# A change to a kernel

A Trainium2 kernel in raw Bass. Each change is traced through the code before it is run; then its result is given, and at the end why.

## The inputs

From the reference program:

~~~python
D_MODEL = 1024
BATCH = 1
SEQ = 512
DEPTH = 2
N_Q_HEADS = 8
N_KV_HEADS = 2
HEAD_DIM = 64
Q_GROUP = N_Q_HEADS // N_KV_HEADS
WINDOW = 128
BLOCK = 128
ROPE_THETA = 500000.0
ROT_DIM = HEAD_DIM // 4
ATTN_WIDTH = N_Q_HEADS * HEAD_DIM
KV_WIDTH = N_KV_HEADS * HEAD_DIM
NEG_INF = -1e30
CONV_WIDTH = D_MODEL // 2
CONV_K = 3
SSM_WIDTH = D_MODEL // 2
SSM_GROUP = 16
SSM_GROUPS = SSM_WIDTH // SSM_GROUP
SSM_STATE = 64
DT_MIN = 1e-3
DT_MAX = 1e-1
N_BRANCH = 3
GATE_WIDTH = N_BRANCH * D_MODEL
FFN_HIDDEN = -(-8 * D_MODEL // (3 * 256)) * 256
NORM_EPS = 1e-6
IN_SIZES = (ATTN_WIDTH, KV_WIDTH, KV_WIDTH, CONV_WIDTH, CONV_WIDTH, CONV_WIDTH, SSM_WIDTH, GATE_WIDTH)
IN_COLS = sum(IN_SIZES)
IN_SPLITS = tuple(int(v) for v in np.cumsum(IN_SIZES)[:-1])
DEPTH_2 = 1
V_DIM = 2 * HEAD_DIM
N_HEADS = D_MODEL // V_DIM
D_QK = 2 * N_HEADS * HEAD_DIM
D_V = N_HEADS * V_DIM
D_CONV = D_MODEL
CONV_WIDTH_2 = 31
D_FF = 4 * D_MODEL
N_BRANCH_2 = 2
N_MOD = 6
Q_BLOCK = 128
def setup_inputs(seed=0):
    out = dict(first_inputs(seed))
    for name, value in second_inputs(seed + 1).items():
        if name != "x":
            out[name + "_2"] = value
    return out
def setup_inputs(seed=0):
    import zlib
    import numpy as np
    out = dict(_drawn_inputs(seed))
    spreads = {}
    factors = {'ssm_a_re': 200.0,
     'lambda_q2_2': 8.0,
     'lambda_k2_2': 8.0,
     'b_gate': 4.754,
     'attn_sinks': 3.469,
     'ssm_a_im': 40.224,
     'ssm_b_re': 55.024,
     'ssm_b_im': 55.296,
     'ssm_c_re': 56.288,
     'ssm_c_im': 55.144,
     'ssm_log_dt': 44.096}
    for name, (base, spread) in spreads.items():
        noise = np.random.default_rng([zlib.crc32(name.encode()), seed]).standard_normal(out[name].shape)
        drawn = base * np.exp(spread * noise) if base else spread * noise
        out[name] = __import__('jax').numpy.asarray(drawn.astype(out[name].dtype))
    for name, factor in factors.items():
        out[name] = (out[name] * factor).astype(out[name].dtype)
    return out
~~~

## The kernel

This version passes the check below. Parts that the changes do not touch are left out, as marked.

~~~python
import concourse.bass as bass
from concourse import mybir
from contextlib import ExitStack, contextmanager
import itertools
import math
F32 = mybir.dt.float32
F32R = mybir.dt.float32r
ALU = mybir.AluOpType
ACT = mybir.ActivationFunctionType
AX = mybir.AxisListType
P = 128
T = 512
# ... lines 13 to 16 left out
EPS = 1e-6
UNIT = 1024
SLOTS = 4
# ... lines 20 to 30 left out
HEADS2, VD = 8, 128
# ... lines 32 to 36 left out
IN_U, IN_K, IN_V, IN_Q, IN_CB, IN_CC, IN_CX, IN_G = 2304, 512, 640, 0, 768, 1280, 1792, 2816
# ... lines 38 to 67 left out
    def done(self, ins):
        ins.then_inc(self.sem, 1)
        self.k += 1
        self.eng.wait_ge(self.sem, self.base + self.k)
# ... lines 72 to 82 left out
def build(nc, d):
    with ExitStack() as top:
# ... lines 85 to 93 left out
        raw = sb(top, "raw", [P, SLOTS, UNIT])
        w_hi = sb(top, "w_hi", [P, SLOTS, UNIT], F32R)
        w_lo = sb(top, "w_lo", [P, SLOTS, UNIT], F32R)
# ... lines 97 to 101 left out
        rstd = sb(top, "rstd", [P, 32])
# ... lines 103 to 112 left out
        ps = top.enter_context(nc.psum_tensor("ps", [P, 8, T], F32))
# ... lines 114 to 122 left out
        lo_done = [sem(f"lo_done{s}") for s in range(SLOTS)]
        used = [sem(f"used{s}") for s in range(SLOTS)]
        slot_sems = raw_in + hi_done + lo_done + used
        acc_free = [sem(f"acc_free{a}") for a in range(2)]
# ... lines 127 to 152 left out
        before = [0]
        def place(u, turn0):
            return (before[0] + u) % SLOTS, turn0 + (before[0] + u) // SLOTS
        def load_unit(sp, u, src, turn0=0):
            s, turn = place(u, turn0)
            if not (isinstance(turn, int) and turn == 0):
                sp.wait_ge(lo_done[s], turn)
            k, n = src.shape[0] // P, src.shape[1]
            dst = raw[:, s, :].rearrange("p (k n) -> p k n", k=k)
            assert k * n == UNIT
            sp.dma_start(dst, src.rearrange("(k p) n -> p k n", p=P)).then_inc(raw_in[s], 16)
        def round_unit(act, u, turn0=0):
            s, turn = place(u, turn0)
            act.wait_ge(raw_in[s], 16 * (turn + 1))
            if not (isinstance(turn, int) and turn == 0):
                act.wait_ge(used[s], turn)
            act.activation(w_hi[:, s, :], raw[:, s, :], ACT.Copy).then_inc(hi_done[s], 1)
# ... lines 170 to 177 stand in the diff
            if not only:
                pe.wait_ge(lo_done[s], turn + 1)
            n = len(outs) * P
            for o, out in enumerate(outs):
                if only is not None and o != only:
# ... lines 183 to 185 left out
                for i, (hi, lo) in enumerate(rhs):
                    if ready is not None and o == 0:
                        ready(i)
                    at = i * n + o * P
                    wh, wl = w_hi[:, s, at:at + P], w_lo[:, s, at:at + P]
# ... lines 191 to 197 left out
        def multiplied(eng, u, turn0=0):
            s, turn = place(u, turn0)
            eng.wait_ge(used[s], turn + 1)
# ... lines 201 to 203 left out
        def dve_add_squares(dve, steps, sq, before=0, turn=0):
# ... lines 205 to 220 left out
        def pool_rsqrt(pool, turn, width=NB):
            pool.wait_ge(mean_done, turn + 1)
            pool.tensor_tensor(rstd[:, 0:width], rstd[:, 0:width], neg_half[:, 0:width], ALU.pow).then_inc(rstd_done, 1)
# ... lines 224 to 236 left out
        def dve_rest(dve, steps, tiles, gain, h_hi, h_lo, sq, total=0):
            for n, kt in enumerate(tiles):
                dve.wait_ge(h_hi_done, n + 1)
                dve.scalar_tensor_tensor(h_lo[:, kt, :], x[:, kt, :], gain[:, kt:kt + 1], h_hi[:, kt, :].bitcast(F32),
                                         ALU.mult, ALU.subtract).then_inc(h_lo_done, 1)
# ... lines 242 to 253 left out
        def act_next(act, tiles, gain, hi, sq, ready):
            for kt in tiles:
                ready(kt)
                act.activation(hi[:, kt, :], x[:, kt, :], ACT.Identity, scale=gain[:, kt:kt + 1], bias=0.0).then_inc(next_hi, 1)
# ... lines 258 to 266 left out
        def act_keep_row(act, row):
            act.wait_ge(spread, 1)
            act.activation(row, ps[:, SPREAD_BANK, :], ACT.Copy).then_inc(row_kept, 1)
        def act_normed(act, tiles, src, h_hi):
            for kt in tiles:
                act.wait_ge(normed, kt + 1)
                act.activation(h_hi[:, kt, :], src[:, kt, :], ACT.Copy).then_inc(h_hi_done, 1)
# ... lines 274 to 428 left out
        def mixer1(l, loaded, rounded, following):
# ... lines 430 to 432 left out
            with ExitStack() as st:
# ... lines 434 to 447 left out
                bias = biases[:, l, :]
                att = sb(st, "att", [P, 6, 4])
                z = m[:, 0:3, :].rearrange("p a t -> p (a t)")[:, 0:2 * (T + 2)].rearrange("p (a t) -> p a t", a=2)
                conv = m[:, 3:5, :]
# ... lines 452 to 474 left out
                def pcol(name, i, w=1):
                    return par[:, P1[name][0] + i:P1[name][0] + i + w]
                def banks(gi):
                    a = gi % 2
                    return ps[:, 2 * a:2 * a + 2, :]
                def full(eng, gi):
                    multiplied(eng, START1[gi] + (0 if G1[gi][0] in HALF else 1))
                def emptied(eng, gi):
                    eng.wait_ge(acc_free[gi % 2], gi // 2 + 1)
                with nc.Block() as block:
                    @block.sync
                    def _(sp):
# ... lines 487 to 505 left out
                        for gi, (name, p) in enumerate(G1):
# ... lines 507 to 515 left out
                            else:
                                at = {"u": IN_U, "kv": IN_K, "q": IN_Q, "cc": IN_CC, "cx": IN_CX, "cb": IN_CB,
# ... lines 518 to 523 left out
                    def _(pool):
                        fractions_at = {START1[SINES_AT_0 + 1]: 0}
                        fractions_at.update({START1[gi] + AHEAD: ct for gi, ct in ANGLES_AT.items() if ct})
                        for un in range(UNITS1 + AHEAD):
                            if un == SLOTS:
                                pool_rsqrt(pool, 0)
                            if un in fractions_at:
                                pool.wait_ge(arg_done, fractions_at[un] + 1)
                                pool.tensor_tensor(arg, argr, arg, ALU.subtract).then_inc(frac_done, 1)
# ... lines 533 to 535 left out
                    def _(pe):
# ... lines 537 to 560 left out
                        def inputs(ct):
# ... lines 562 to 564 left out
                            for half in range(2):
                                if half:
                                    pe.wait_ge(bu_half, ct + 1)
                                for part in range(2):
                                    for n in range(STEP):
                                        for j in (half, half + 2):
                                            r = slice(32 * j, 32 * j + 32)
                                            w = bT[r, part, ct, :] if n == STEP - 1 else bpow[r, part, n, :]
                                            at = 256 * half + P * part
# ... lines 574 to 601 left out
                        def probs(a):
# ... lines 603 to 606 left out
                            for hh in range(GROUP):
                                for b in range(0 if n else 1, 2):
                                    at = (hh * 2 + b) * P
# ... lines 610 to 710 left out
                    def _(act):
# ... lines 712 to 726 left out
                        def take_u(p):
                            full(act, p)
                            act.activation(u[:, 2 * p:2 * p + 2, :].rearrange("p a (n c) -> p a n c", n=STEP),
                                           banks(p).rearrange("p a (c n) -> p a n c", n=STEP), ACT.Copy)\
                                .then_inc(acc_free[p], 1)
# ... lines 732 to 752 left out
                        act.activation(trig[:, 0, 0:T].rearrange("p (n c) -> p n c", n=STEP),
                                       ps[:, SPREAD_BANK, :].rearrange("p (c n) -> p n c", n=STEP), ACT.Copy).then_inc(row_kept, 1)
# ... lines 755 to 784 left out
                        def exps(a):
# ... lines 786 to 789 left out
                            for hh in range(GROUP):
                                ins = act.activation(sc[:, hh, lo:], sc[:, hh, lo:], ACT.Exp, bias=att[:, 1, hh:hh + 1],
                                                     accum_out=att[:, 4, hh:hh + 1])
# ... lines 793 to 796 left out
                        def pt_copy(a):
# ... lines 798 to 801 left out
                            act.activation(pt[:, :, b0:, :], src[:, :, b0:, :], ACT.Copy).then_inc(pt_done, 1)
# ... lines 803 to 809 left out
                        def prod_round(dst, src, scale, wait=True):
                            if wait:
                                n_prod[0] += 1
                                act.wait_ge(prod_ready, n_prod[0])
                            act.activation(dst, src, ACT.Copy, scale=scale).then_inc(prod_hi, 1)
                        act.wait_ge(h_lo_done, len(rest) + KD)
                        for gi, (name, p) in enumerate(G1):
# ... lines 817 to 823 left out
                            if gi - 1 in GELU_AT:
                                act.wait_ge(gelu_in, GELU_AT[gi - 1] + 1)
                                act.activation(yw, yw, ACT.Tanh, scale=math.sqrt(2 / math.pi)).then_inc(gelu_th, 1)
# ... lines 827 to 839 left out
                            if name == "ao" and p == 0:
                                multiplied(act, START1[at1[("gs", 3)]] + 1)
                                act.wait_ge(ys_done, 4)
                                prod_round(h_hi[:, 0:4, :], u[:, :, :], 0.5, wait=False)
# ... lines 844 to 851 left out
                            if name in ("q", "cc", "kv"):
                                full(act, gi)
                                if name == "kv":
                                    act.wait_ge(ssm_y, SSM_TILES)
                                    step.done(act.activation(k[:, 0, :], src[:, 0, :], ACT.Copy))
                                    act.activation(vT, src[:, 1, :], ACT.Copy).then_inc(done, 1)
                                else:
                                    if name == "cc" and p == 1:
                                        emptied(act, at1[("cx", 0)])
                                    act.activation(q[:, two, :] if name == "q" else cc, src, ACT.Copy).then_inc(done, 1)
                            elif name in ("gc", "ga", "gs"):
# ... lines 863 to 873 left out
                                step.done(act.activation(dst[:, 0, :], src[:, 0, :], ACT.Tanh, scale=0.5,
                                                         bias=bias[:, b:b + 1]))
                                act.activation(dst[:, 1, :], src[:, 1, :], ACT.Tanh, scale=0.5,
                                               bias=bias[:, b + 1:b + 2]).then_inc(done, 1)
                            elif name == "cb":
                                emptied(act, gi)
                                prod_round(s_hi[:, two, :], conv, 1.0, wait=False)
                            elif name == "gl":
# ... lines 882 to 884 left out
                                act.activation(q[:, 0:2, :], src, ACT.Tanh, scale=0.5).then_inc(done, 1)
# ... lines 886 to 890 left out
                    def _(dve):
                        step = Count(dve, dve_step)
                        tt, ts, stt = dve.tensor_tensor, dve.tensor_scalar, dve.scalar_tensor_tensor
# ... lines 894 to 970 left out
                        def rests_x(tiles):
                            for kt in tiles:
                                dve.wait_ge(h_hi_done, kt + 1)
                                dve.scalar_tensor_tensor(h_lo[:, kt, :], x[:, kt, :], gain[:, kt:kt + 1],
                                                         h_hi[:, kt, :].bitcast(F32), ALU.mult, ALU.subtract).then_inc(h_lo_done, 1)
                        cm = Count(dve, mean_done)
# ... lines 977 to 1061 left out
                        def prod_rest(dst_lo, dst_hi, src, scale):
                            n_prod[0] += 1
                            dve.wait_ge(prod_hi, n_prod[0])
                            if scale == 1.0:
                                pl.done(tt(dst_lo, src, dst_hi.bitcast(F32), ALU.subtract))
                            else:
                                pl.done(stt(dst_lo, src, scale, dst_hi.bitcast(F32), ALU.mult, ALU.subtract))
# ... lines 1069 to 1148 left out
                        for gi, (name, p) in enumerate(G1):
# ... lines 1150 to 1152 left out
                            def freed(ins):
                                ins.then_inc(acc_free[gi % 2], 1)
                                dve.wait_ge(acc_free[gi % 2], gi // 2 + 1)
# ... lines 1156 to 1209 left out
                            elif name == "gl":
                                emptied(dve, gi)
                                pr.done(stt(q[:, 2:4, :], q[:, 0:2, :], 1.0, u[:, two, :], ALU.add, ALU.mult))
                                at = slice(4 + 2 * p, 6 + 2 * p)
# ... lines 1214 to 1221 left out
        def ffn1(l, loaded, rounded, following):
# ... lines 1223 to 1238 left out
            with ExitStack() as st:
# ... lines 1240 to 1250 left out
                with nc.Block() as block:
# ... lines 1252 to 1381 left out
                    def _(act):
# ... lines 1383 to 1388 left out
                        act.activation(c_col[:, 1, :], c_col[:, 0, :], ACT.Tanh, scale=0.5).then_inc(ada_th, 1)
# ... lines 1390 to 1429 left out
                        for n in range(ups):
# ... lines 1431 to 1433 left out
                            if n == ups - 1:
                                act.wait_ge(ada_parts, 1)
                                for part, bank in zip(of_parts, part_banks):
                                    act.activation(part, bank, ACT.Copy).then_inc(ada_kept, 1)
# ... lines 1438 to 1448 left out
                    def _(dve):
                        step = Count(dve, dve_step)
                        tt, ts, stt = dve.tensor_tensor, dve.tensor_scalar, dve.scalar_tensor_tensor
                        cm = Count(dve, mean_done)
# ... lines 1453 to 1553 left out
        def ffn2(loaded, rounded):
# ... lines 1555 to 1566 left out
            with ExitStack() as st:
# ... lines 1568 to 1571 left out
                scale = ffn_gains
                with nc.Block() as block:
# ... lines 1574 to 1728 left out
                    def _(dve):
                        step = Count(dve, dve_step)
                        tt, ts, stt = dve.tensor_tensor, dve.tensor_scalar, dve.scalar_tensor_tensor
                        gain = scale[:, 0:8]
                        cm = Count(dve, mean_done)
# ... lines 1734 to 1738 left out
                        for kt in range(KD + 1):
# ... lines 1740 to 1742 left out
                            if kt:
                                dve.wait_ge(h_hi_done, kt)
                                stt(h_lo[:, kt - 1, :], sq[:, kt - 1, :], mod[:, 23 + kt:24 + kt], h_hi[:, kt - 1, :].bitcast(F32),
                                    ALU.add, ALU.subtract).then_inc(h_lo_done, 1)
# ... lines 1747 to 1801 left out
        def order2():
# ... lines 1803 to 1805 left out
            for name in ("q", "k", "v", "gc", "ga", "cv", "wo"):
                groups += [(name, p) for p in range(4)]
            return groups
        G2 = order2()
        UNITS2 = 2 * len(G2)
        at2 = {g: i for i, g in enumerate(G2)}
        COL2 = {"ua": 0, "ub": D, "q": 2 * D, "k": 3 * D, "v": 4 * D, "gc": 5 * D, "ga": 6 * D}
        CONV_AT = 2
        SIDE_TAPS = 6
        FIRST_SIDE = TAPS - SIDE_TAPS
        TAP_BANK = 5
        FIRST_BANK = 4
        LN_AT = 18
        TOGETHER = [((1, 0), (0, 2 * P)), ((2, ), (0, )), ((3, ), (0, ))]
# ... lines 1820 to 1831 stand in the diff
        PRODUCTS_AT = halves_from(at2[("ga", 3)], 2, [range(n, n + 2) for n in range(0, KD, 2)])
        CV3 = at2[("cv", 3)]
        SPREADS_AT = {(CV3 - 1, 3): range(0, 2), (CV3, 0): range(2, 4), (CV3, 3): range(4, 8)}
        HEAD_BANK = [4, 6, 4, 6, 5, 7, 4, 6]
        KEEP_AT = {(LN_AT, 1): (0, SUM_BANK), (LN_AT + 1, 3): (1, SUM_BANK), (CV3 - 2, 3): (2, 4), (CV3 - 1, 3): (3, 5)}
        def mixer2(loaded, rounded, following):
            with ExitStack() as st:
                h_hi, h_lo = a_hi, a_lo
                q, k, gc = b_hi_32, b_lo_32, c_pair_32
                u = sb(st, "m_u", [P, KD, PAD + T])
                conv = sb(st, "m_conv", [P, KD, T])
# ... lines 1843 to 1848 left out
                vT = gc
                att = x
                cos_t, sin_t = pr[:, 0, 0, :], pr[:, 0, 1, :]
                rot, taps_w = pr[:, 1, 0, 0:P], pr[:, 1, 1, 0:TAPS * KD]
                tmp, lambdas = pt[:, 0, :], pt[:, 1, 0:4 * HD]
                glu_a, glu_b = q[:, 0:2, :], q[:, 2:4, :]
                gain1, gain_post, neg_lam, head_gain, lam_t = (small[:, 0:8], small[:, 8:16], small[:, 16:17],
# ... lines 1856 to 1861 stand in the diff
                def pcol(name, i=0, w=1):
                    return par[:, P2[name][0] + i:P2[name][0] + i + w]
                def banks(gi):
                    return ps[:, 2 * (gi % 2):2 * (gi % 2) + 2, :]
                def full(eng, gi):
                    multiplied(eng, 2 * gi + 1)
                def emptied(eng, gi):
                    eng.wait_ge(acc_free[gi % 2], gi // 2 + 1)
                with nc.Block() as block:
                    @block.sync
                    def _(sp):
# ... lines 1873 to 1877 left out
                        def group(gi):
                            name, p = G2[gi]
                            w = {"cv": d["conv_w_out2"], "wo": d["w_o2"]}.get(name, d["w_in2"])
                            c = COL2.get(name, 0) + 256 * p
# ... lines 1882 to 1884 left out
                        for gi in range(len(G2)):
# ... lines 1886 to 1889 left out
                            if gi == at2[("wo", 1)]:
                                sp.wait_ge(spilled, 16)
                                sp.wait_ge(heads_done, HEADS2)
# ... lines 1893 to 1896 left out
                    def _(pool):
                        pool_steps, roped = Count(pool, pool_step), Count(pool, rope_done)
                        summed = Count(pool, tap_summed)
                        for un in range(UNITS2 + AHEAD):
# ... lines 1901 to 1926 left out
                            if un in (2 * CV3 + 2, 2 * CV3 + 4):
                                r = (un - 2 * CV3 - 2) // 2
                                these = slice(16 * r, 16 * r + 16)
# ... lines 1930 to 1941 left out
                    def _(pe):
# ... lines 1943 to 1949 left out
                        def scores(i):
                            hd, ns, ats = ITEMS2[i]
# ... lines 1952 to 1969 left out
                        def values(i):
                            hd, ns, ats = ITEMS2[i]
# ... lines 1972 to 2098 left out
                    def _(act):
# ... lines 2100 to 2106 left out
                        for kt in range(KD):
                            act.wait_ge(normed, kt + 1)
                            act.activation(h_hi[:, kt, :], sq[:, kt, :], ACT.Identity, bias=mod[:, kt:kt + 1])\
# ... lines 2110 to 2113 left out
                        def exps(i):
                            hd, ns, ats = ITEMS2[i]
                            act.wait_ge(s_max, i + 1)
                            if i >= 2:
                                act.wait_ge(pt_full, i - 1)
                            for m, (n, at) in enumerate(zip(ns, ats)):
# ... lines 2120 to 2126 stand in the diff
                            act.activation(pt[:, i % 2, 0:w], ps[:, 6, 0:w], ACT.Copy).then_inc(pt_done, 1)
                        def o_copy(i):
                            hd, ns, ats = ITEMS2[i]
# ... lines 2130 to 2136 stand in the diff
                        def prod_round(dst, src, scale):
                            n_prod[0] += 1
                            act.wait_ge(prod_ready, n_prod[0])
                            act.activation(dst, src, ACT.Copy, scale=scale).then_inc(prod_hi, 1)
                        for gi, (name, p) in enumerate(G2):
                            two = slice(2 * p, 2 * p + 2)
                            done = acc_free[gi % 2]
                            def slot(i):
                                if 2 <= i < len(ITEMS2) + 2:
# ... lines 2146 to 2153 stand in the diff
                                act.wait_ge(glu_done, kt // 2 + 1)
                                act.wait_ge(half_w_done, 1)
                                if tap_half:
                                    act.wait_ge(tap_summed, 5 * (tap_half // 2) + 2 * (tap_half % 2))
                                for m in range(3):
# ... lines 2159 to 2161 left out
                                    bias = pcol("conv_b", kt) if j == 0 else 0.0
                                    act.activation(tap_prod[m], src, ACT.Identity, scale=w, bias=bias).then_inc(tap_made, 1)
                            if gi == LN_AT + 1:
                                for kt in range(KD):
                                    act.wait_ge(centred, kt + 1)
                                    act.activation(sq[:, kt, :], conv[:, kt, :], ACT.Square).then_inc(squares, 1)
                            for half in range(HALVES):
                                if (gi, half) in KEEP_AT:
                                    n, bank = KEEP_AT[gi, half]
                                    if n == 2:
                                        act.wait_ge(s_max, len(ITEMS2))
                                    act.wait_ge(parts, n + 1)
# ... lines 2174 to 2193 stand in the diff
                            src = banks(gi)
                            full(act, gi)
                            if name == "ua":
                                if p:
                                    act.wait_ge(glu_done, p)
                                act.activation(glu_a, src, ACT.Copy).then_inc(done, 1)
                            elif name == "ub":
                                act.activation(glu_b, src, ACT.Tanh, scale=0.5).then_inc(done, 1)
                            elif name in ("q", "k"):
                                if name == "q" and p == 0:
                                    act.wait_ge(glu_done, 4)
                                if name == "q":
                                    act.activation(q[:, two, :], src, ACT.Copy, scale=HD ** -0.5).then_inc(done, 1)
                                else:
                                    act.activation(k[:, two, :], src, ACT.Copy).then_inc(done, 1)
                            elif name == "v":
                                if p == 2:
                                    act.wait_ge(conv_done, 2 * KD)
                                act.activation(vT[:, two, :], src, ACT.Copy).then_inc(done, 1)
                            elif name in ("gc", "ga"):
# ... lines 2214 to 2217 left out
                            elif name == "wo":
                                for o in range(2):
                                    act.activation(conv[:, 2 * p + o, :], src[:, o, :], ACT.Square).then_inc(squares, 1)
                                for o in range(2):
                                    t = 2 * p + o
                                    ins = act.activation(att[:, t, :], src[:, o, :], ACT.Identity, scale=gain_post[:, t:t + 1],
                                                         bias=0.0)
# ... lines 2225 to 2250 left out
                    def _(dve):
                        step = Count(dve, dve_step)
                        tt, ts, stt = dve.tensor_tensor, dve.tensor_scalar, dve.scalar_tensor_tensor
# ... lines 2254 to 2257 left out
                        cm = Count(dve, mean_done)
# ... lines 2259 to 2265 left out
                        for kt in range(KD + 1):
# ... lines 2267 to 2269 left out
                            if kt:
                                dve.wait_ge(h_hi_done, kt)
                                stt(h_lo[:, kt - 1, :], sq[:, kt - 1, :], mod[:, kt - 1:kt], h_hi[:, kt - 1, :].bitcast(F32),
                                    ALU.add, ALU.subtract).then_inc(h_lo_done, 1)
# ... lines 2274 to 2295 left out
                        def taps(half):
# ... lines 2297 to 2299 left out
                            for j in range(first, last):
                                w = taps_w[:, KD * j + kt:KD * j + kt + 1]
                                src = u[:, kt, j:j + T]
                                if j == 0:
                                    step.done(ts(acc, src, w, None, ALU.mult))
                                else:
                                    ins = stt(acc, src, w, acc, ALU.mult, ALU.add)
                                    (cd if j == 12 else step).done(ins)
                            if half % 2:
                                dve.wait_ge(tap_summed, 5 * (kt + 1))
                                cd.done(stt(conv[:, kt, :], acc, 0.5, tap_sum, ALU.mult, ALU.add))
                        sm = Count(dve, s_max)
                        rdy = Count(dve, p_ready)
                        def maxima(i):
                            hd, ns, ats = ITEMS2[i]
                            dve.wait_ge(s_full, i + 1)
                            at = ats[0] + ns[0] * P
                            diag = ps[:, 4:6, at:at + len(ns) * P].rearrange("p c (n k) -> p c n k", k=P)
                            mask = band[:, P:2 * P].unsqueeze(1).unsqueeze(1).to_broadcast([P, 2, len(ns), P])
                            step.done(tt(diag, diag, mask, ALU.add))
                            for m, (n, at) in enumerate(zip(ns, ats)):
                                (sm if n == ns[-1] else step).done(
                                    dve.tensor_reduce(stat[i % 2][:, 8 * m + 2:8 * m + 4], ps[:, 4:6, at:at + (n + 1) * P],
                                                      AX.X, ALU.max, negate=True))
                        def combine(i):
# ... lines 2325 to 2335 stand in the diff
                        pl = Count(dve, prod_lo)
                        def prod_rest(kt, src):
                            n_prod[0] += 1
                            dve.wait_ge(prod_hi, n_prod[0])
                            pl.done(stt(h_lo[:, kt, :], src, 0.5, h_hi[:, kt, :].bitcast(F32), ALU.mult, ALU.subtract))
                        rs = Count(dve, rope_sin)
                        gd, ct = Count(dve, glu_done), Count(dve, centred)
                        lr, hdn = Count(dve, ln_ready), Count(dve, heads_done)
# ... lines 2344 to 2353 stand in the diff
                            Count(dve, rstd_kept, r).done(tt(rstd[:, these], rstd[:, these], in_range[:, these], ALU.mult))
# ... lines 2355 to 2360 stand in the diff
                            if CONV_AT <= gi < CONV_AT + 16:
                                taps(gi - CONV_AT)
                            if gi == LN_AT:
                                dve.wait_ge(spread, 2)
                                for kt in range(KD):
                                    ct.done(tt(conv[:, kt, :], conv[:, kt, :], ps[:, SPREAD_BANK, :], ALU.subtract))
                            if gi == LN_AT + 2:
                                dve_mean(dve, SUM_BANK, 1, cm, div=1.0)
# ... lines 2369 to 2375 left out
                            for half in range(HALVES):
                                for i in STEPS_AT.get((gi, half), []):
# ... lines 2378 to 2381 left out
                                for kt in CENTRED_AT.get((gi, half), []):
                                    step.done(stt(conv[:, kt, :], conv[:, kt, :], pcol("conv_ln_g", kt),
                                                  ps[:, SUM_BANK, :], ALU.mult, ALU.mult))
                                    lr.done(ts(conv[:, kt, :], conv[:, kt, :], pcol("conv_ln_b", kt), None, ALU.add))
                                for kt in GATED_AT.get((gi, half), []):
                                    dve.wait_ge(ln_th, kt + 1)
                                    pready.done(stt(conv[:, kt, :], ln_tanh[:, kt, :], 1.0, conv[:, kt, :], ALU.add, ALU.mult))
                                for kt in PRODUCTS_AT.get((gi, half), []):
                                    prod_rest(kt, conv[:, kt, :])
                                if (gi, half) == (CV3 - 1, 0):
                                    head_means(0, 6)
                                if (gi, half) == (CV3 - 1, 2):
                                    head_roots(0)
                                if (gi, half) == (CV3, 0):
                                    head_means(1, 7)
                                if (gi, half) == (CV3, 2):
                                    head_roots(1)
                                for hd in SPREADS_AT.get((gi, half), []):
                                    if hd == 4:
                                        for kt in range(4):
                                            prod_rest(kt, gc[:, kt, :])
# ... lines 2403 to 2438 stand in the diff
                                    prod_rest(hd, gc[:, hd, :])
                        for kt in range(1, KD - 1):
                            dve.wait_ge(squares, 2 * KD + kt + 1)
                            (Count(dve, square_sum, 0) if kt == KD - 2 else step).done(
                                tt(conv[:, 0, :], conv[:, 0, :], conv[:, kt, :], ALU.add))
                        dve.wait_ge(squares, 2 * KD + KD)
                        dve_mean(dve, SUM_BANK, 4, cm)
                        dve.wait_ge(spread, 3 + HEADS2 + 1)
                        dve.wait_ge(x_back, 16)
                        emptied(dve, len(G2) - 2)
                        emptied(dve, len(G2) - 1)
                        scaled_pair, xd = Count(dve, pair_scaled), Count(dve, x_done)
                        row = ps[:, SPREAD_BANK, :].unsqueeze(1).to_broadcast([P, 2, T])
                        for p in range(0, 4, 2):
                            first, other = slice(2 * p, 2 * p + 2), slice(2 * p + 2, 2 * p + 4)
# ... lines 2454 to 2497 left out
        half = rot // 2
# ... lines 2499 to 2543 left out
        np.broadcast_to(lambdas, (P, 256))], axis=1)
    ins = {"xT": f["x"][0].T, "par1": np.stack(par1), "par2": par2, "const": _consts(),
           "bT": bT.reshape(DEPTH, P, 2, 4, P), "cT": cT.reshape(DEPTH, P, 2, 4, P),
           "bS": bS.reshape(DEPTH, P, 2, 4 * P),
           "gains": np.concatenate([_cols(f[n][l]) for n in ("norm_mix", "norm_ffn") for l in range(DEPTH)], axis=1)}
    for n in ("w_in", "w_attn_o", "w_conv_o", "w_ssm_glu", "w_ssm_o", "w_mix_o", "w_ffn_in", "w_ffn_out"):
        ins[n] = f[n]
# ... lines 2551 to 2568 left out
~~~

## The check

Each version is built for the chip and then run in the instruction-level simulator with its race detector on. The run must end, and the outputs must be finite and agree with the reference within bounds. A version can fail by a data race, a semaphore race, a deadlock, NaN or inf, wrong values, a read of memory that it has not written, or a refusal by the build. The simulator fills memory that was never written with NaN and refuses most reads of bytes that still belong to an earlier tile. The race detector takes semaphore waits and drains, with what follows from them, as order. Queue order serves between TensorE's matmuls and transposes, except in the row-tile case below; on another engine it does not order a compute instruction's write after an earlier compute instruction's read, whatever the distance. It also counts as data races, when nothing orders them, two engines on one PSUM bank and 32-partition quadrant, reads included; two matmuls from different row tiles of one tiling mode into one bank and quadrant; and two Pool instructions in which different Q7 cores both read or both write the same 16 partitions, the cores being counted from each operand's start partition. A wait on an engine's compute instruction covers its earlier compute instructions. Most reads of SBUF or PSUM bytes last written under another tensor's name are refused, padding included.

## Change 1, to the kernel above

~~~diff
--- before.py
+++ after.py
@@ -170,8 +170,10 @@
         def rest_unit(pool, u, turn0=0):
             s, turn = place(u, turn0)
             pool.wait_ge(hi_done[s], turn + 1)
-            pool.tensor_tensor(w_lo[:, s, :], raw[:, s, :], w_hi[:, s, :].bitcast(F32), ALU.subtract)\
-                .then_inc(lo_done[s], 1)
+            for at in (0, UNIT // 2):
+                here = slice(at, at + UNIT // 2)
+                ins = pool.tensor_tensor(w_lo[:, s, here], raw[:, s, here], w_hi[:, s, here].bitcast(F32), ALU.subtract)
+            ins.then_inc(lo_done[s], 1)
         def multiply_unit(pe, u, outs, rhs, first, last, turn0=0, only=None, ready=None, between=None,
                           tile_done=None):
             s, turn = place(u, turn0)
@@ -1820,12 +1822,14 @@
         ITEMS2 = [(h, ns, ats) for h in range(HEADS2) for ns, ats in TOGETHER]
         WIDTH2 = [ats[-1] + (ns[-1] + 1) * P for _h, ns, ats in ITEMS2]
         EXPS2 = list(itertools.accumulate([2 * len(ns) for _h, ns, _a in ITEMS2], initial=0))
+        SUM_UNIT = 1.0 / T
         HALVES = 4
         N_STEPS = len(ITEMS2) + 3
         def halves_from(gi, half, values):
             return {divmod(HALVES * gi + half + n, HALVES): v for n, v in enumerate(values)}
         STEPS_AT = {at: [i] for at, i in halves_from(LN_AT + 3, 1, range(N_STEPS)).items()}
-        HEADS_AT = halves_from(at2[("cv", 0)], 2, range(HEADS2))
+        HEADS_AT = halves_from(at2[("cv", 0)], 2, [(0, ), (1, ), (2, 3), (), (4, ), (5, 6), (7, )])
+        CV_TAKEN_AT = {(at2[("cv", p + 1)], 1): at2[("cv", p)] for p in range(2)}
         CENTRED_AT = halves_from(LN_AT + 2, 3, [range(n, n + 2) for n in range(0, KD, 2)])
         TANH_AT = halves_from(LN_AT + 3, 1, [range(n, n + 2) for n in range(0, KD, 2)])
         GATED_AT = halves_from(LN_AT + 4, 0, [range(n, n + 2) for n in range(0, KD, 2)])
@@ -1856,6 +1860,10 @@
                                                                small[:, 17:18], small[:, 18:22])
                 stat = [small[:, 24 + 16 * b:40 + 16 * b] for b in range(2)]
                 in_range = small[:, 56:88]
+                first_sums, limits, floors = ([u[:, 2 * i + r, T:T + 16] for r in range(2)] for i in range(3))
+                def sum_at(hd, n):
+                    at = 4 * n + hd % 4
+                    return first_sums[hd // 4][:, at:at + 1]
                 of_parts = [sq[:, 7, :], sq[:, 0, :], k[:, 0, :], k[:, 1, :]]
                 tap_sum, tap_prod = gc[:, 4, :], [gc[:, 5 + m, :] for m in range(3)]
                 half_w = pr[:, 1, 1, 256:256 + SIDE_TAPS * KD]
@@ -2120,7 +2128,8 @@
                                 here, s = slice(at, at + (n + 1) * P), stat[i % 2][:, 8 * m:8 * m + 8]
                                 for c in range(2):
                                     ed.done(act.activation(pr[:, i % 2, c, here], ps[:, 4 + c, here], ACT.Exp,
-                                                           bias=s[:, 2 + c:3 + c], accum_out=s[:, 4 + c:5 + c]))
+                                                           bias=s[:, 2 + c:3 + c],
+                                                           accum_out=s[:, 5:6] if c else sum_at(hd, n)))
                         def pt_copy(i):
                             w = WIDTH2[i]
                             act.wait_ge(pt_full, i + 1)
@@ -2130,7 +2139,7 @@
                             act.wait_ge(o_full, i + 1)
                             if i == 0:
                                 act.wait_ge(spilled, 16)
-                            act.activation(att[:, hd, ns[-1] * P:(ns[0] + 1) * P], ps[:, 7, 0:len(ns) * P], ACT.Copy)\
+                            act.activation(att[:, hd, ns[-1] * P:(ns[0] + 1) * P], ps[:, 7, 0:len(ns) * P], ACT.Copy, scale=SUM_UNIT)\
                                 .then_inc(o_hi, 1)
                         ed, lt = Count(act, exps_done), Count(act, ln_th)
                         n_prod = [0]
@@ -2146,8 +2155,13 @@
                                     pt_copy(i - 2)
                                 if 3 <= i:
                                     o_copy(i - 3)
+                                products()
                                 if i < len(ITEMS2):
                                     exps(i)
+                            def products():
+                                for kt in PRODUCTS_AT.get((gi, half), []):
+                                    multiplied(act, 2 * at2[("ga", 3)] + kt // 4)
+                                    prod_round(h_hi[:, kt, :], conv[:, kt, :], 0.5)
                             tap_half = gi - CONV_AT
                             if 0 <= tap_half < 2 * KD:
                                 kt = tap_half // 2
@@ -2174,20 +2188,18 @@
                                     act.activation(of_parts[n], ps[:, bank, :], ACT.Copy).then_inc(part_kept, 1)
                                 for s in STEPS_AT.get((gi, half), []):
                                     slot(s)
+                                if (gi, half) not in STEPS_AT:
+                                    products()
                                 if half % 2 == 0:
                                     prefetch(2 * gi + 1 + half // 2 + AHEAD)
                                 for kt in TANH_AT.get((gi, half), []):
                                     act.wait_ge(ln_ready, kt + 1)
                                     lt.done(act.activation(ln_tanh[:, kt, :], conv[:, kt, :], ACT.Tanh, scale=0.5))
-                                for kt in PRODUCTS_AT.get((gi, half), []):
-                                    multiplied(act, 2 * at2[("ga", 3)] + kt // 4)
-                                    prod_round(h_hi[:, kt, :], conv[:, kt, :], 0.5)
                                 if (gi, half) == (CV3, 3):
                                     multiplied(act, 2 * CV3)
                                     for kt in range(4):
                                         prod_round(h_hi[:, kt, :], gc[:, kt, :], 0.5)
-                                if (gi, half) in HEADS_AT:
-                                    hd = HEADS_AT[gi, half]
+                                for hd in HEADS_AT.get((gi, half), []):
                                     act.wait_ge(clipped, hd + 1)
                                     act.activation(conv[:, hd, :], conv[:, hd, :], ACT.Square, scale=1.0 / 16.0)\
                                         .then_inc(squares, 1)
@@ -2325,11 +2337,10 @@
                             hd, ns, ats = ITEMS2[i]
                             s = stat[i % 2][:, 0:8 * len(ns)].rearrange("p (m c) -> p m c", c=8)
                             dve.wait_ge(exps_done, EXPS2[i + 1])
-                            step.done(dve.reciprocal(s[:, :, 6:8], s[:, :, 4:6]))
-                            step.done(ts(s[:, :, 7], s[:, :, 7], neg_lam, None, ALU.mult))
+                            step.done(dve.reciprocal(s[:, :, 7], s[:, :, 5]))
                             for m, (n, at) in enumerate(zip(ns, ats)):
                                 p1, p2 = (pr[:, i % 2, c, at:at + (n + 1) * P] for c in range(2))
-                                step.done(ts(p1, p1, s[:, m, 6:7], None, ALU.mult))
+                                step.done(stt(s[:, m, 7:8], sum_at(hd, n), neg_lam, s[:, m, 7:8], ALU.mult, ALU.mult))
                                 (rdy if n == ns[-1] else step).done(stt(p1, p2, s[:, m, 7:8], p1, ALU.mult, ALU.add))
                         n_prod = [0]
                         pready = Count(dve, prod_ready)
@@ -2344,10 +2355,14 @@
                         def head_means(r, bank):
                             these = slice(16 * r, 16 * r + 16)
                             src = ps[:, bank, 0:16]
+                            squared, limit, floor = first_sums[r], limits[r], floors[r]
+                            step.done(tt(squared, squared, squared, ALU.mult))
+                            step.done(ts(limit, squared, SUM_UNIT ** 2 * 2.0 ** 120, None, ALU.mult))
+                            step.done(ts(floor, squared, SUM_UNIT ** 2 * EPS, None, ALU.mult))
                             dve.wait_ge(sums_done, 3 + r)
-                            step.done(ts(in_range[:, these], src, 2.0 ** 120, None, ALU.is_lt))
+                            step.done(tt(in_range[:, these], src, limit, ALU.is_lt))
                             step.done(ts(rstd[:, these], src, 2.0 ** 120, 256.0 / VD, ALU.min, ALU.mult))
-                            cm.done(ts(rstd[:, these], rstd[:, these], EPS, None, ALU.add))
+                            cm.done(tt(rstd[:, these], rstd[:, these], floor, ALU.add))
                         def head_roots(r):
                             these = slice(16 * r, 16 * r + 16)
                             dve.wait_ge(rstd_done, 3 + r)
@@ -2355,6 +2370,22 @@
                         def head_normed(hd):
                             dve.wait_ge(spread, 3 + hd + 1)
                             hdn.done(stt(ga[:, hd, :], ga[:, hd, :], head_gain, ps[:, HEAD_BANK[hd], :], ALU.mult, ALU.mult))
+                        def cv_taken(gi):
+                            p, src = G2[gi][1], banks(gi)
+                            full(dve, gi)
+                            emptied(dve, at2[("gc", p)])
+                            for o in range(2):
+                                t = 2 * p + o
+                                if gi == CV3 and o:
+                                    for kt in (4, 5):
+                                        prod_rest(kt, gc[:, kt, :])
+                                step.done(ts(gc[:, t, :], gc[:, t, :], 1.0, None, ALU.add))
+                                ins = stt(gc[:, t, :], src[:, o, :], pcol("conv_b_out", t), gc[:, t, :], ALU.add, ALU.mult)
+                                if o:
+                                    ins.then_inc(acc_free[gi % 2], 1)
+                                    emptied(dve, gi)
+                                else:
+                                    step.done(ins)
                         for gi, (name, p) in enumerate(G2):
                             two = slice(2 * p, 2 * p + 2)
                             src = banks(gi)
@@ -2403,36 +2434,23 @@
                                     head_normed(hd)
                                     if hd < 6:
                                         pready.done(tt(gc[:, hd, :], gc[:, hd, :], ga[:, hd, :], ALU.add))
-                                if (gi, half) in HEADS_AT:
-                                    if HEADS_AT[gi, half] == 0:
+                                for hd in HEADS_AT.get((gi, half), []):
+                                    if hd == 0:
                                         dve.wait_ge(prod_lo, KD)
                                         emptied(dve, at2[("ga", 2)])
                                         emptied(dve, at2[("ga", 3)])
-                                    hd = HEADS_AT[gi, half]
                                     dve.wait_ge(o_hi, len(TOGETHER) * (hd + 1))
                                     ts(conv[:, hd, :], att[:, hd, :], 2.0 ** 64, -2.0 ** 64, ALU.min, ALU.max)\
                                         .then_inc(clipped, 1)
                                     step.done(stt(ga[:, hd, :], ga[:, hd, :], 1.0, att[:, hd, :], ALU.add, ALU.mult))
+                                if (gi, half) in CV_TAKEN_AT:
+                                    cv_taken(CV_TAKEN_AT[gi, half])
                             if name == "ub":
                                 emptied(dve, gi - 1)
                                 emptied(dve, gi)
                                 gd.done(stt(u[:, two, PAD:], glu_b, 1.0, glu_a, ALU.add, ALU.mult))
-                            if name == "cv":
-                                full(dve, gi)
-                                emptied(dve, at2[("gc", p)])
-                                for o in range(2):
-                                    t = 2 * p + o
-                                    if gi == CV3 and o:
-                                        for kt in (4, 5):
-                                            prod_rest(kt, gc[:, kt, :])
-                                    step.done(ts(gc[:, t, :], gc[:, t, :], 1.0, None, ALU.add))
-                                    ins = stt(gc[:, t, :], src[:, o, :], pcol("conv_b_out", t), gc[:, t, :],
-                                              ALU.add, ALU.mult)
-                                    if o:
-                                        ins.then_inc(acc_free[gi % 2], 1)
-                                        emptied(dve, gi)
-                                    else:
-                                        step.done(ins)
+                            if name == "cv" and p >= 2:
+                                cv_taken(gi)
                             if gi == CV3:
                                 for hd in (6, 7):
                                     pready.done(tt(gc[:, hd, :], gc[:, hd, :], ga[:, hd, :], ALU.add))
~~~

### Trace

1. The hunks in order.
 - `rest_unit`: one Pool subtract becomes two over halves of the 1024 columns; only the second increments `lo_done[s]`.
 - Tables: `SUM_UNIT` = 1/512, `HEADS_AT` becomes tuples, new `CV_TAKEN_AT`.
 - Names: `first_sums`, `limits`, `floors` in `u[:, 0..5, T:T+16]`, and `sum_at`.
 - `exps`: `accum_out` of c=0 goes to `sum_at`, that of c=1 to `s[:, 5:6]`.
 - `o_copy`: scale `SUM_UNIT`.
 - ACT `products()`: moved before `exps` and before `prefetch`.
 - ACT heads: loop over tuples.
 - `combine`: first map left unnormalized.
 - `head_means`: limit and floor per row.
 - `cv_taken`: the cv body, called later for p = 0 and 1.

2. `rest_unit`. Both instructions start at partition 0, so core k keeps its own 16 partitions. Columns 0..511 and 512..1023 are disjoint, so neither half needs the other. Both follow `pool.wait_ge(hi_done[s], turn + 1)`. Does `lo_done` cover the first half? The check takes a wait on a compute instruction as covering that engine's earlier compute instructions, and the count stays 1 per unit, which suits `sp.wait_ge(lo_done[s], turn)`. Closed.

3. Positions. The tables give q 8..11, k 12..15, v 16..19, gc 20..23, ga 24..27, cv 28..31, wo 32..35, if the left-out head of `order2` holds the eight ua/ub groups; `CONV_AT = 2` and `LN_AT = 18` (CONV_AT + 16) fit. Steps run from (21,1) for 24+3 = 27 positions, ending at (27,3). Heads now stand at (28,2): 0; (28,3): 1; (29,0): 2,3; (29,1): none; (29,2): 4; (29,3): 5,6; (30,0): 7. Each is no later than before, and the order 0..7 is kept, so `clipped` and `squares` counts keep their meaning.

4. Space in `u`. Its row is PAD+T columns; T..T+15 needs PAD of at least 16. The tap source `u[:, kt, j:j + T]` with 31 taps needs PAD at least 30, so columns 512..527 exist. `sum_at(hd, n)` is row hd//4 of `first_sums`, column 4n + hd%4: n 0..3 by four heads fills exactly 0..15. The first item (0, (1,0)) writes columns 4 and 0; item 12 (head 4) writes columns 4 and 0 of the second row; the last (7, (3,)) writes column 15. No NaN column is left for `head_means`.

5. Do these writes race with older readers of `u`? DVE taps end at group 17. ACT's first `exps` waits `s_max`, set by DVE after its taps, and DVE had waited `tap_summed`, which follows ACT's own tap products through Pool. That also orders ACT's write after ACT's earlier reads. `ln_tanh` is defined in left-out lines; whether it lives in `u` cannot be read. If it takes columns 0..511 there, the new columns lie beyond it. Nothing printed places a live reader or writer on 512..527 after the taps.

6. `combine` by hand, item 0, ns = (1,0). DVE waits `exps_done` 4. The reciprocal writes s7 of both m, shape [P,2], from column 5, which ACT wrote in c=1. `step.done` waits. For m=0, s7 = s1 * neg_lam / s2, done; then p1 = p2*s7 + p1. The middle `step` and final `rdy` are as before. The item with one n has shape [P,1]. Columns 4 and 6 are now unread. Stat reuse: ACT at i ≥ 2 waits `pt_full` i-1, which follows PE's use of p_ready, after this read. `sum_at` bytes are written once per (hd, n). Closed.

7. Arithmetic. p1 is now s1 times the normalized map, so att = (s1/512)·O. Mean square gains (s1/512)²; EPS becomes `SUM_UNIT ** 2 * EPS` times s1², and the limit 2^120 gains the same factor. s1 is at least about 1 because the maximum is subtracted, so the root cancels the factor. Clipping at 2^64 keeps sums at 128·2^128/256 = 2^127, finite. The row layout must match the 16 columns of `ps[:, bank, 0:16]`; the matmul for them is left out. 4n + hd%4 fits a matmul per query tile with four head columns, and also the 16 columns per half.

8. `head_means` operands: `tt(in_range, src, limit, is_lt)` has one PSUM and one SBUF input, which the Trainium skill's PSUM page allows (at most one tensor input from PSUM). Each dependent pair is separated by `step.done`. The in-place square follows DVE's own waited reads. In r=0 heads 0..3 have all finished; r=1 likewise. Closed.

9. `products()`. Placed at (27,2), (27,3), (28,0), (28,1). At (27,2) slot 25 calls it after `o_copy(22)`; at (27,3) slot 26 after `o_copy(23)`; the other two positions are not in `STEPS_AT`, so the second call runs. Never twice. It waits unit 54 for kt 0..3 and 55 for kt 4..7. Can standing before `prefetch` deadlock? At (28,0) the prefetch rounds unit 56+AHEAD, which PE needs after unit 55, so unit 55 does not wait on it. At (27,2) unit 54 was rounded earlier. `gi` and `half` are read at call time. Closed.

10. `cv_taken`, group 28 at (29,1). It waits `full(28)`, reads banks 0 and 1; PE's group 29 is in banks 2 and 3, and group 30 must wait `acc_free[0]` = 15. `full(28)` needs unit 57, independent of group 30. DVE at (29,0) needs only `o_hi` up to 12, set by (27,3). No cycle. Group 29 at (30,1) frees `acc_free[1]` = 15; PE's group 31 waits for it.

11. Question: before (30,1) DVE meets `dve.wait_ge(sums_done, 3)` at (30,0). If PE issued that sum inside group 31, DVE and PE would wait on each other. The PE lines are left out. ACT keeps the part at (29,3), and for the second set keeps at (30,3) with `head_means` at (31,0), so the pattern puts the first sum at about (30,0), inside group 30, whose bank is freed at (29,1). Heads 0..3 are squared by (29,0), earlier than formerly. No printed line gives a cycle.

12. Consumers of the late cv. Spread heads 0,1 at (30,3) need gc 0,1 from (29,1); heads 2,3 at (31,0) need gc 2,3 from (30,1). Both precede in DVE order, each with a wait: `step.done` after t even, `emptied` after t odd. Group 30 is taken at its end, 31 at its end with kt 4,5 `prod_rest` inside, as before.

13. Forecast. No certain fault found. The riskiest new access is the sum column in `u`, closed by `s_max` over the taps; the riskiest order is the late cv, closed by `CV_TAKEN_AT` at (29,1) and (30,1) before PE needs those banks. What remains is the unseen PE sum place and column layout. A pass is expected.

Verdict before the run: it passes the check (chance of passing: 80 in 100).

### Result

The version passed the check. It also gave the right result on a Trainium2 chip.

## Why change 1 passed

A near version deadlocked:

~~~text
DeadlockException: Deadlock detected!
simulate(): machine quiescent with 55 timeline(s) still parked — deadlock:
  core 0 I-13072: parked on SemWait { wait: SyncWait { sync_type: semaphore, id: 109, ant_name: Some("lo_done1"), wait_mode: sem_ge_imm, wait_value: Some(83), wait_reg: None }, receive_overhead_ns: 0 }
  core 0 I-13493: parked on SemWait { wait: SyncWait { sync_type: semaphore, id: 105, ant_name: Some("hi_done1"), wait_mode: sem_ge_imm, wait_value: Some(83), wait_reg: None }, receive_overhead_ns: 35 }
[cut]
~~~

From that version to this one:

~~~diff
--- before.py
+++ after.py
@@ -2156,9 +2156,11 @@
                                 if 3 <= i:
                                     o_copy(i - 3)
+                                products()
+                                if i < len(ITEMS2):
+                                    exps(i)
+                            def products():
                                 for kt in PRODUCTS_AT.get((gi, half), []):
                                     multiplied(act, 2 * at2[("ga", 3)] + kt // 4)
                                     prod_round(h_hi[:, kt, :], conv[:, kt, :], 0.5)
-                                if i < len(ITEMS2):
-                                    exps(i)
                             tap_half = gi - CONV_AT
                             if 0 <= tap_half < 2 * KD:
@@ -2187,4 +2189,6 @@
                                 for s in STEPS_AT.get((gi, half), []):
                                     slot(s)
+                                if (gi, half) not in STEPS_AT:
+                                    products()
                                 if half % 2 == 0:
                                     prefetch(2 * gi + 1 + half // 2 + AHEAD)
~~~

The easiest break is the moved rounding. `PRODUCTS_AT` begins at `halves_from(at2[("ga", 3)], 2, ...)`. With ga 3 as group 27 (the head of `order2` is left out), its places are (27,2), (27,3), (28,0) and (28,1), two tiles each. `STEPS_AT` covers 27 places from (21,1), ending at (27,3). `slot` therefore serves only tiles 0 to 3. Tiles 4 to 7 are served by `if (gi, half) not in STEPS_AT:` followed by `products()`.

The near version had the loop inside `slot` alone, so `prod_hi` stops at 4 there. DVE, at (28,0), calls `prod_rest(4, ...)` and waits for 5. It never reaches the first head's `then_inc(clipped, 1)`. ACT then stops in (28,2), at the latest at `act.wait_ge(clipped, hd + 1)` (`AHEAD` is not printed, so the prefetch just before it may already wait for PE), and rounds no later unit. The parked `hi_done1` wait for 83 is likely Pool's in `rest_unit`, and the `lo_done1` wait for 83 likely SP's in `load_unit`; both stand downstream. The message prints neither ACT's nor DVE's wait, so that link is likely.

The rule comes from the code: every `prod_hi` count that DVE waits for needs an ACT instruction to raise it.

The trace in hindsight. Step 9 decided it: "the other two positions are not in `STEPS_AT`, so the second call runs" is exactly the line that the near version lacked, and its slots 25 and 26 and units 54 and 55 recount correctly. The forecast step nevertheless named other places as riskiest. Step 3 rested on the left-out head of `order2`, step 7 on the unseen column layout of the sums matmul, and step 11 on the unseen place of PE's sums. The pass settles these doubts for this version: no cycle over `sums_done`, and values within the check's bounds. Where `ln_tanh` lives, open in step 5, remains unprinted, but no race was reported. The chip's right result is given separately.

To carry over. When work keyed by one schedule table is moved into a function called from another table, list the keys of both and confirm that every key outside the second still reaches a call, since another engine waits for each count.
